# A change to a kernel

A Trainium2 kernel in raw Bass. Each change is traced through the code before it is run; then its result is given, and at the end why.

## The inputs

From the reference program:

~~~python
D_MODEL = 1024
BATCH = 1
SEQ = 512
DEPTH = 2
DEC_BATCH = 8
DEC_SEQ = 16
PAST_LEN = 256
CHUNK = 64
N_HEADS = 8
N_KV_HEADS = 2
HEAD_DIM = 64
GQA_GROUP = N_HEADS // N_KV_HEADS
ATT_WIDTH = N_HEADS * HEAD_DIM
KV_WIDTH = N_KV_HEADS * HEAD_DIM
IDX_HEADS = 8
IDX_DIM = 32
TOPK_MAX = 256
Q_BLOCK = 128
SGU_GROUPS = 4
SGU_CHUNK = 128
SGU_WIDTH = 512
SGU_GDIM = SGU_WIDTH // SGU_GROUPS
N_GROUPS = 4
EXP_PER_GROUP = 8
EXP_TOPK = 2
EXP_HIDDEN = 128
ROPE_THETA = 10000.0
EPS = 1e-6
IN_SPLITS = (ATT_WIDTH, KV_WIDTH, KV_WIDTH, IDX_HEADS * IDX_DIM, IDX_DIM, IDX_HEADS, SGU_WIDTH, SGU_WIDTH, D_MODEL, D_MODEL)
IN_OFFSETS = tuple(int(o) for o in np.cumsum(IN_SPLITS)[:-1])
IN_COLS = int(sum(IN_SPLITS))
kernel_name = 'hybrid_dsa_sgu_hmoe_stream_step'
_drawn_inputs = setup_inputs
def setup_inputs(seed: int = 0) -> dict:
    key = jax.random.key(seed)
    ks = jax.random.split(key, 23)
    def nrm(k, shape, scale):
        return scale * jax.random.normal(k, shape, jnp.float32)
    L, D = DEPTH, D_MODEL
    return {
        'x_prompt': nrm(ks[0], (BATCH, SEQ, D), 1.0),
        'x_sample': nrm(ks[1], (DEC_BATCH, DEC_SEQ, D), 1.0),
        'cache_k': nrm(ks[2], (L, DEC_BATCH, PAST_LEN, N_KV_HEADS, HEAD_DIM), 1.0),
        'cache_v': nrm(ks[3], (L, DEC_BATCH, PAST_LEN, N_KV_HEADS, HEAD_DIM), 1.0),
        'cache_kidx': nrm(ks[4], (L, DEC_BATCH, PAST_LEN, IDX_DIM), 1.0),
        'norm1': 1.0 + nrm(ks[5], (L, D), 0.02),
        'w_in': nrm(ks[6], (L, D, IN_COLS), D ** -0.5),
        'sgu_ln_g': 1.0 + nrm(ks[7], (L, SGU_WIDTH), 0.02),
        'sgu_ln_b': nrm(ks[8], (L, SGU_WIDTH), 0.02),
        'sgu_w': nrm(ks[9], (L, SGU_GROUPS, SGU_CHUNK, SGU_CHUNK), SGU_CHUNK ** -0.5),
        'sgu_b': 1.0 + nrm(ks[10], (L, SGU_GROUPS, SGU_CHUNK), 0.1),
        'w_pa': nrm(ks[11], (L, ATT_WIDTH, D), ATT_WIDTH ** -0.5),
        'w_pb': nrm(ks[12], (L, SGU_WIDTH, D), SGU_WIDTH ** -0.5),
        'w_out': nrm(ks[13], (L, D, D), D ** -0.5),
        'norm2': 1.0 + nrm(ks[14], (L, D), 0.02),
        'w_rg': nrm(ks[15], (L, D, N_GROUPS), D ** -0.5),
        'b_rg': nrm(ks[16], (L, N_GROUPS), 0.01),
        'w_re': nrm(ks[17], (L, D, N_GROUPS * EXP_PER_GROUP), D ** -0.5),
        'b_re': nrm(ks[18], (L, N_GROUPS * EXP_PER_GROUP), 0.01),
        'w_eg': nrm(ks[19], (L, N_GROUPS, EXP_PER_GROUP, D, EXP_HIDDEN), D ** -0.5),
        'w_eu': nrm(ks[20], (L, N_GROUPS, EXP_PER_GROUP, D, EXP_HIDDEN), D ** -0.5),
        'w_ed': nrm(ks[21], (L, N_GROUPS, EXP_PER_GROUP, EXP_HIDDEN, D), EXP_HIDDEN ** -0.5),
        'final_norm': 1.0 + nrm(ks[22], (D,), 0.02),
    }
def setup_inputs(seed=0):
    import zlib
    import numpy as np
    out = dict(_drawn_inputs(seed))
    spreads = {}
    factors = {'sgu_ln_b': 2.982, 'b_rg': 2.946, 'final_norm': 2.816}
    for name, (base, spread) in spreads.items():
        noise = np.random.default_rng([zlib.crc32(name.encode()), seed]).standard_normal(out[name].shape)
        drawn = base * np.exp(spread * noise) if base else spread * noise
        out[name] = jnp.asarray(drawn.astype(out[name].dtype))
    for name, factor in factors.items():
        out[name] = (out[name] * factor).astype(out[name].dtype)
    return out
~~~

## The kernel

This version passes the check below. Parts that the changes do not touch are left out, as marked.

~~~python
from contextlib import ExitStack
import numpy as np
import concourse.bass as bass
from concourse import mybir
F32, I32, U32 = mybir.dt.float32, mybir.dt.int32, mybir.dt.uint32
ALU = mybir.AluOpType
ACT = mybir.ActivationFunctionType
AX = mybir.AxisListType
P = 128
DEPTH, D = 2, 1024
SEQ, STREAMS, FRAMES, PAST = 512, 8, 16, 256
PT = SEQ // P
# ... lines 13 to 15 left out
HEADS, KV, HD = 8, 2, 64
GQ = HEADS // KV
# ... lines 18 to 24 left out
K0, V0, QI0, KI0, WI0 = 512, 640, 768, 1024, 1056
QKV_W = 1064
KW = (QKV_W - K0) // 2
SK0 = (0, QI0)
# ... lines 29 to 32 left out
KEYS = [P * (t + 1) for t in range(PT)] + [PAST + FRAMES]
MB_AT = [sum(KEYS[:t]) for t in range(NT)]
MB_W = sum(KEYS)
NEG = -3.3e38
SEL = -3.4e38
OFF = -1e30
SLOTS = 4
SLOT_W = KD * BLK
# ... lines 41 to 62 left out
assert AT_WIDE + 3 * COLS_T <= sum(KEYS)
NOWHERE = 1e6
(KU, IU, QU, KCU, VU, UU, VCU, SU) = range(8)
# ... lines 66 to 70 left out
UNIT_DMAS = {u: 1 for u in range(16)} | {IU: 3, KCU: 4, VCU: 2, PABU[0]: 4, PABU[1]: 4}
SLOT_OF = [u % SLOTS for u in range(12)] + [SLOTS, 0, 1, 2]
FREED_BY = {12: VCU, 13: GAU[0], 14: GBU[0], 15: PABU[0]} | {u: u - SLOTS for u in range(SLOTS, 12)}
# ... lines 74 to 78 left out
    here = [v for v in LOADED if v % PLACES == i]
    return L * len(here) + len([v for v in here if v <= e])
PER_LAYER = dict(
# ... lines 82 to 88 stand in the diff
    onehot_ready=2, table_psum=1, table_ready=1, sq1_done=5, rs1_ready=5, rs_wide_ready=1)
def prior(name, L):
    return L * PER_LAYER[name]
SG_BANK = (5, 6, 7, 2, 3)
# ... lines 93 to 108 stand in the diff
    ctx = ExitStack()
    with ctx:
        def sb(name, shape):
            return ctx.enter_context(nc.sbuf_tensor(name, shape, F32))
        def sem(name):
            return ctx.enter_context(nc.semaphore(name))
        ctx.enter_context(nc.allow_non_contiguous_dma("small parameters"))
        x = sb("x", [P, NT, D])
        xt = sb("xt", [P, KD, ROWS])
        qkv = sb("qkv", [P, NT, QKV_W])
        uv = sb("uv", [P, 2, NT, BLK])
        ring = sb("ring", [P, SLOTS, SLOT_W])
        att = sb("att", [P, GQ, ROWS])
        sgt = sb("sgt", [P, SG, ROWS])
        mb = sb("mb", [P, MB_W])
        kt = sb("kt", [P, SEQ])
        scr = sb("scr", [P, 2048])
        ident = sb("ident", [P, P])
# ... lines 127 to 133 stand in the diff
        sbias = sb("sbias", [P, 2, SG])
        corner = sb("corner", [P, SG, FRAMES])
        stat = sb("stat", [P, 150])
# ... lines 137 to 139 left out
        more = sb("more", [P, 4096])
        counted = sb("counted", [P, (ALWAYS + 2 * REST) * (EXPERTS + 1)])
# ... lines 142 to 144 left out
        mx, nmx, den, rden = (stat[:, 60 + PBUF * i:60 + PBUF * (i + 1)] for i in range(4))
# ... lines 146 to 152 left out
        kit = att[:, :, :].rearrange("p a b -> p (a b)")[:, 1024:1536]
        kis = att[:, :, :].rearrange("p a b -> p (a b)")[:, 1536:1536 + 2 * KEYS[PT]].rearrange(
            "p (s k) -> p s k", s=2)
# ... lines 156 to 162 stand in the diff
        ks_rep = [sgt_flat[:, 2048:2176], sgt_flat[:, 2176:2304]]
        def score(t):
            return mb[:, MB_AT[t]:MB_AT[t] + KEYS[t]]
# ... lines 166 to 172 stand in the diff
        sgw_flat = [ring[:, SU % SLOTS, 3072 + 512 * i:3584 + 512 * i] for i in range(2)]
        sgw_t = [sgw_flat[i].rearrange("p (g i) -> p g i", g=SG) for i in range(2)]
        def mbv(at, w):
# ... lines 176 to 210 left out
        before = scr[:, 1728:1856]
# ... lines 212 to 245 left out
        banks = [ctx.enter_context(nc.psum_tensor(f"bank{i}", [P, BLK], F32)) for i in range(8)]
        s_const = sem("s_const")
        s_ident = sem("s_ident")
        s_pool = sem("s_pool")
        s_rope = sem("s_rope")
        s_x = [sem(f"s_x{t}") for t in range(NT)]
        s_gain = sem("s_gain")
        more_gains = sem("more_gains")
        s_out = sem("s_out")
        s_fin = sem("s_fin")
        x_in = [sem(f"x_in{q}") for q in range(XBUF)]
        y_out = [sem(f"y_out{z}") for z in range(YBUF)]
        x_over, y_over = sem("x_over"), sem("y_over")
        more_up, more_down, over_rows_ready = sem("more_up"), sem("more_down"), sem("over_rows_ready")
        params, ln_loaded, wr_loaded = sem("params"), sem("ln_loaded"), sem("wr_loaded")
        kv_out, sguv_out = sem("kv_out"), sem("sguv_out")
        slot = [sem(f"slot{i}") for i in range(SLOTS + 1)]
        names = ("rden_ready u_ready ks_rep_done turned_idx unit_done rows_sent sq_done x_new rs_ready xt_psum xt_done "
                 "proj_psum proj_free rope_done rep_done kx_psum kx_done qis_done idx_psum idx_relu idx_used qk_psum "
                 "qk_done s_psum p_raw p_exp p_ready pt_psum pt_done pv_done o_psum o_done ks_psum ks_done qts_done "
# ... lines 266 to 279 stand in the diff
        up_in = [sem(f"up_in{i}") for i in range(PLACES)]
        down_in = [sem(f"down_in{i}") for i in range(PLACES)]
        xd = nc.dram_tensor("xd", (ROWS, XW), F32, kind="Internal").ap()
# ... lines 283 to 290 left out
        def key_scores(at, L):
            t = IDX_TILES[at]
            s = score(t)
            for h in range(IH):
                m = IH * at + h
                nc.vector.wait_ge(idx_relu, prior("idx_relu", L) + m + 1)
                w = qkv[:, t, WI0 + h:WI0 + h + 1]
                r = relu_b[m % 4][:, 0:KEYS[t]]
# ... lines 299 to 305 left out
        def _(sp):
# ... lines 307 to 315 left out
            sp.dma_start(x[:, PT, :], a["x_sample"].rearrange("b t d -> (b t) d")).then_inc(s_x[PT], 16)
            for L in range(DEPTH):
# ... lines 318 to 394 left out
                sp.wait_ge(rs_wide_ready, prior("rs_wide_ready", L) + 1)
# ... lines 396 to 434 left out
            sp.dma_start(o[1].rearrange("b t d -> (b t) d"), x[:, PT, :]).then_inc(s_out, 16)
            sp.wait_ge(s_out, 16 * NT)
        @block.gpsimd
        def _(pool):
            def power(dst, src, scale, ready, n, out_sem, w=NT):
                pool.wait_ge(ready, n)
                pool.tensor_scalar(dst, src, scale, EPS, ALU.mult, ALU.add).then_inc(s_pool, 1)
                pool.wait_ge(s_pool, 1)
                pool.sem_clear(s_pool)
                pool.tensor_tensor(dst, dst, half[:, 0:w], ALU.pow).then_inc(out_sem, 1)
            pool.memset(ident[:, :], 0.0)
            pool.memset(half, -0.5).then_inc(s_pool, 1)
            pool.wait_ge(s_pool, 1)
            pool.sem_clear(s_pool)
            pool.affine_select(out=ident[:, :], in_=ident[:, :], compare_op=ALU.not_equal, fill=1.0,
                               base=0, pattern=[[-1, P]], channel_multiplier=1).then_inc(s_ident, 1)
            pool.dma_start(rope_t[:, :, :], a["rope"].rearrange("t p c -> p t c")).then_inc(s_rope, 16)
# ... lines 452 to 458 stand in the diff
            pool.wait_ge(s_pool, 1)
            pool.affine_select(out=tril[:, :], in_=tril[:, :], compare_op=ALU.is_ge, fill=0.0,
                               base=0, pattern=[[-1, P]], channel_multiplier=1)
            pool.affine_select(out=own[:, :], in_=own[:, :], compare_op=ALU.is_ge, fill=0.0,
                               base=0, pattern=[[-FRAMES, STREAMS]], channel_multiplier=1).then_inc(s_pool, 1)
            pool.wait_ge(s_pool, 2)
            pool.affine_select(out=own[:, :], in_=own[:, :], compare_op=ALU.is_ge, fill=0.0,
                               base=FRAMES - 1, pattern=[[FRAMES, STREAMS]], channel_multiplier=-1).then_inc(s_pool, 1)
            pool.wait_ge(s_pool, 3)
            for b in range(STREAMS):
# ... lines 469 to 475 stand in the diff
            for L in range(DEPTH):
                for t in range(NT):
# ... lines 478 to 484 left out
                for b in range(STREAMS):
                    q = slice(FRAMES * b, FRAMES * (b + 1))
                    pool.dma_start(sbias[q, 1, :], a["sgu_b"][L][:, 0:FRAMES].rearrange("g i -> i g")).then_inc(params, 16)
                    pool.dma_start(corner[q, :, :], a["sgu_w"][L][:, 0:FRAMES, 0:FRAMES].rearrange("g i j -> i g j")).then_inc(params, 16)
                for t in range(NT):
                    pool.wait_ge(turned_idx, prior("turned_idx", L) + t + 1)
                    dst = ki_rep[:, t * P:(t + 1) * P] if t < PT else kis_rep
                    if t == PT:
                        pool.tensor_copy(qis_rep[:, :, :, :],
                                         qkv[:, t, QI0:KI0].rearrange("p (h d) -> p h d", h=IH).unsqueeze(2).broadcast_to([P, IH, 4, ID]))
                    pool.tensor_copy(dst.rearrange("p (c d) -> p c d", c=4),
                                     over(qkv[:, t, KI0:KI0 + ID], 4, 1, [P, 4, ID])).then_inc(rep_done, 1)
                for t in range(NT):
                    pool.wait_ge(rope_done, prior("rope_done", L) + t + 1)
                    for c0, w, n in ((K0, P, 0), (V0, P, 1), (KI0, ID, 2)):
# ... lines 500 to 505 left out
                        pool.dma_start(dst, qkv[:, t, c0:c0 + w]).then_inc(kv_out, 16)
                pool.wait_ge(unit_done, prior("unit_done", L) + SU - SLOTS + 1)
# ... lines 508 to 510 left out
                for g in range(KV):
                    c0 = K0 + HD * g
                    pool.tensor_copy(ks_rep[g].rearrange("p (c d) -> p c d", c=2),
                                     over(qkv[:, PT, c0:c0 + HD], 2, 1, [P, 2, HD])).then_inc(ks_rep_done, 1)
                pool.wait_ge(idx_used, prior("idx_used", L) + IH * len(IDX_TILES))
                for g in range(KV):
                    q = qkv[:, PT, 0:512].rearrange("p (j g d) -> p j g d", g=KV, j=GQ)[:, :, g, :]
                    pool.tensor_copy(q_rep[g].rearrange("p (j c d) -> p j c d", j=GQ, c=2),
                                     q.unsqueeze(2).broadcast_to([P, GQ, 2, HD])).then_inc(rep_done, 1)
# ... lines 520 to 532 left out
                pool.dma_start(o[8][L].rearrange("b t c -> (b t) c"), uv[:, 1, PT, :]).then_inc(sguv_out, 16)
# ... lines 534 to 543 left out
                pool.tensor_copy(rs_wide, rs.unsqueeze(2).broadcast_to([P, NT, XW - D])).then_inc(rs_wide_ready, 1)
# ... lines 545 to 547 left out
                def index(b, w, q):
                    if type(b) is int:
                        return table[:, w, BLOCK_AT[b]:BLOCK_AT[b] + 1]
                    pool.tensor_copy(now[w][q], table[:, w, bass.ds(b, 1)]).then_inc(s_pool, 1)
                    pool.wait_ge(s_pool, 1)
                    pool.sem_clear(s_pool)
# ... lines 554 to 566 left out
                for b in range(NB):
# ... lines 568 to 572 left out
                    if b == OVER_AT - PLACES // 2:
                        pool.wait_ge(over_rows_ready, L + 1)
                        for v in range(ALWAYS):
                            i = (2 * OVER_AT + v) % PLACES
                            for dst, w, landed_sem in ((places[i][0][:, 0:1024], "w_eg", more_up),
                                                       (places[i][0][:, 1024:2048], "w_eu", more_up),
                                                       (places[i][1], "w_ed", more_down)):
                                rows = (a[w].rearrange("l g e f d -> (l g e f) d") if w == "w_ed" else
# ... lines 581 to 594 left out
        def _(pe):
            pe.wait_ge(s_ident, 1)
            idm = ident[:, :]
# ... lines 598 to 614 left out
            for L in range(DEPTH):
# ... lines 616 to 682 left out
                pe.transpose(banks[0][:, 0:P], kis_rep, idm).then_inc(kx_psum, 1)
# ... lines 684 to 717 left out
                pe.wait_ge(rope_done, prior("rope_done", L) + PT)
# ... lines 719 to 726 left out
                pe.wait_ge(qk_done, prior("qk_done", L) + 1 + GQ)
                def stream_keys(g, step):
# ... lines 729 to 735 left out
                    else:
                        pe.wait_ge(ks_rep_done, prior("ks_rep_done", L) + g + 1)
                        pe.wait_ge(ks_done, prior("ks_done", L) + g + 1)
                        mm = pe.transpose(banks[g][:, 0:P], ks_rep[g], idm)
                    mm.then_inc(ks_psum, 1)
                def stream_queries(g):
                    pe.wait_ge(rep_done, prior("rep_done", L) + NT + 1 + g)
                    pe.wait_ge(ks_done, prior("ks_done", L) + 3 + g)
                    for j in range(GQ):
                        mm = pe.transpose(banks[2 + g][:, j * P:(j + 1) * P], q_rep[g][:, j * P:(j + 1) * P], idm)
                    mm.then_inc(ks_psum, 1)
# ... lines 747 to 752 left out
                for g in range(KV):
                    stream_keys(g, 2)
                for g in range(KV):
# ... lines 756 to 758 left out
                for m in range(2):
                    pe.wait_ge(swm_ready, prior("swm_ready", L) + m + 1)
                    pe.wait_ge(ks_done, prior("ks_done", L) + 5 + m)
                    src = unit(SU)[:, 1024 * m:1024 * m + 512]
                    for g in range(SG):
                        mm = pe.transpose(banks[m][:, g * P:(g + 1) * P], src[:, g * P:(g + 1) * P], idm)
                    mm.then_inc(sw_psum, 1)
                proj_job(3 * NT + 4)
                pe.wait_ge(proj_free, prior("proj_free", L) + DENSE_JOBS - 1)
                pe.wait_ge(sw_done, prior("sw_done", L) + 2)
                def logits(p):
# ... lines 770 to 775 stand in the diff
                        if t < PT:
# ... lines 777 to 785 stand in the diff
                        pe.wait_ge(qts_done, prior("qts_done", L) + 2)
                    for n in (2 * p, 2 * p + 1):
                        t, j, g = ATT_UNITS[n]
                        pe.wait_ge(p_ready, prior("p_ready", L) + n + 1)
                        if n >= 2:
                            pe.wait_ge(pt_done, prior("pt_done", L) + n - 1)
                        blocks = range(t + 1) if t < PT else (0, 1, 3)
                        for i, c in enumerate(blocks):
                            mm = pe.transpose(banks[2 + n % 2][:, i * P:(i + 1) * P],
                                              probs[n % PBUF][:, c * P:(c + 1) * P], idm)
                        mm.then_inc(pt_psum, 1)
# ... lines 797 to 803 stand in the diff
                            for h in range(KV):
                                r = slice(HD * h, HD * h + HD)
                                mm = pe.matmul(banks[4][r, j * P:(j + 1) * P], qkv[:, c, V0 + HD * h:V0 + HD * h + HD],
# ... lines 807 to 824 stand in the diff
                logits(0)
                logits(1)
                for p in range(NAP):
                    if p + 2 < NAP:
                        logits(p + 2)
# ... lines 830 to 836 stand in the diff
                def gating(t):
                    pe.wait_ge(ln_done, prior("ln_done", L) + 2 * NT + t + 1)
                    for g in range(SG):
                        mm = pe.matmul(banks[SG_BANK[t]][:, g * P:(g + 1) * P], sgw_t[t // PT][:, g, :],
                                       uv[:, 1, t, g * P:(g + 1) * P], start=True, stop=True)
                    mm.then_inc(sg_psum, 1)
                def gated_across(t):
                    pe.wait_ge(sg_used, prior("sg_used", L) + t + 1)
                    for g in range(SG):
                        mm = pe.transpose(banks[SG_BANK[t]][:, g * P:(g + 1) * P], uv[:, 0, t, g * P:(g + 1) * P], idm)
                    mm.then_inc(sgt_psum, 1)
                for n in range(2 * NT):
# ... lines 849 to 863 left out
                    if n == 0:
# ... lines 865 to 867 left out
                        pe.wait_ge(o_done, prior("o_done", L) + NT)
# ... lines 869 to 947 left out
                def hidden_across(z):
                    pe.transpose(banks[7][:, 0:P], hidden[z], idm).then_inc(ht_psum[L], 1)
# ... lines 950 to 1017 left out
        def _(act):
# ... lines 1019 to 1025 left out
            for L in range(DEPTH):
# ... lines 1027 to 1048 left out
                act.activation(kis[:, :, 0:PAST], banks[0][:, :].rearrange("p (s k) -> p s k", s=2), ACT.Copy).then_inc(kx_done, 1)
                proj_out(2 * NT)
                for i, dst in enumerate((kit, qit[:, 0, :], qit[:, 1, :])):
                    act.wait_ge(kx_psum, prior("kx_psum", L) + i + 2)
                    act.activation(dst, banks[1 + i][:, :], ACT.Copy).then_inc(kx_done, 1)
# ... lines 1054 to 1060 left out
                for at, t in enumerate(IDX_TILES):
                    if at >= 2:
                        proj_out(2 * NT + at)
                    for h in range(IH):
# ... lines 1065 to 1068 left out
                        act.activation(relu_b[m % 4][:, 0:KEYS[t]], banks[m % 4][:, 0:KEYS[t]], ACT.Relu).then_inc(idx_relu, 1)
                proj_out(2 * NT + 4)
                for i, dst in enumerate([kt[:, :]] + [qt[:, j, :] for j in range(GQ)]):
                    act.wait_ge(qk_psum, prior("qk_psum", L) + i + 1)
                    act.activation(dst, banks[i][:, :], ACT.Copy).then_inc(qk_done, 1)
                proj_out(3 * NT)
                def stream_keys(g, step):
                    act.wait_ge(ks_psum, prior("ks_psum", L) + (2 * g + step + 1 if step < 2 else 5 + g))
# ... lines 1077 to 1086 left out
                    ins.then_inc(ks_done, 1)
# ... lines 1088 to 1096 left out
                for m in range(2):
                    act.wait_ge(sw_psum, prior("sw_psum", L) + m + 1)
                    act.activation(sgw_flat[m], banks[m][:, :], ACT.Copy).then_inc(sw_done, 1)
                proj_out(3 * NT + 4)
                def exps(n):
                    t, k = ATT_UNITS[n][0], n % PBUF
                    act.wait_ge(p_raw, prior("p_raw", L) + n // 2 + 1)
                    act.activation(probs[k][:, 0:KEYS[t]], probs[k][:, 0:KEYS[t]], ACT.Exp,
                                   bias=nmx[:, k:k + 1], scale=ATT_SCALE, accum_out=den[:, k:k + 1]).then_inc(p_exp, 1)
                def normalise(n):
                    t, k = ATT_UNITS[n][0], n % PBUF
                    act.wait_ge(rden_ready, prior("rden_ready", L) + n // 2 + 1)
                    act.activation(probs[k][:, 0:KEYS[t]], probs[k][:, 0:KEYS[t]], ACT.Copy,
                                   scale=rden[:, k:k + 1]).then_inc(p_ready, 1)
                def probs_out(n):
# ... lines 1112 to 1118 stand in the diff
                    act.wait_ge(o_psum, prior("o_psum", L) + t + 1)
                    act.activation(att[:, :, t * P:(t + 1) * P],
                                   banks[4][:, :].rearrange("p (j q) -> p j q", j=GQ), ACT.Copy).then_inc(o_done, 1)
                exps(0)
                exps(1)
                for p in range(NAP):
                    if p - 1 in FILL_AT and FILL_AT[p - 1][2] == KD:
                        proj_out(FILL_AT[p - 1][0])
                    if p >= 2 and TILE_OF[p - 2] != TILE_OF[p - 1]:
                        tile_out(TILE_OF[p - 2])
# ... lines 1129 to 1142 left out
                for t in range(NT):
                    act.wait_ge(sgt_psum, prior("sgt_psum", L) + t + 1)
                    act.activation(sgt[:, :, t * P:(t + 1) * P],
                                   banks[SG_BANK[t]][:, :].rearrange("p (g q) -> p g q", g=SG), ACT.Copy).then_inc(sgt_done, 1)
                for n in range(2 * NT):
# ... lines 1148 to 1150 left out
                    for m in range(2):
                        c0 = 1024 * (n % 2) + 512 * m
                        ins = act.activation(scr[:, c0:c0 + 512], banks[4 * (n % 2) + m][:, :], ACT.Sigmoid,
                                             scale=rs1[:, n % NT:n % NT + 1])
                    ins.then_inc(mg_sig, 1)
                for n in range(2 * NT):
                    t, hf = divmod(n, 2)
                    act.wait_ge(mt_psum, prior("mt_psum", L) + n + 1)
                    act.activation(xt[:, 4 * hf:4 * hf + 4, t * P:(t + 1) * P],
                                   banks[n % 4][:, :].rearrange("p (k q) -> p k q", k=4), ACT.Copy).then_inc(mt_done, 1)
# ... lines 1161 to 1168 left out
                def silu(b, q, z):
                    act.wait_ge(gu_psum[L], b + 1)
                    act.activation(hidden[z], banks[2 + z][:, 0:P], ACT.Silu, scale=xin[q][:, D:D + 1]).then_inc(silu_done[L], 1)
                def across_out(b, z):
                    act.wait_ge(ht_psum[L], b + 1)
                    act.activation(hidden_t[z], banks[7][:, 0:P], ACT.Copy).then_inc(ht_ready[L], 1)
# ... lines 1175 to 1201 left out
        def _(dve):
            V = nc.vector
            count, last = [0], {}
            def then(ins):
                count[0] += 1
                ins.then_inc(dve_chain, 1)
                dve.wait_ge(dve_chain, count[0])
# ... lines 1209 to 1238 left out
            def step(t, make, *args, **kwargs):
                dve.wait_ge(dve_chain, last[t])
                make(*args, **kwargs).then_inc(dve_chain, 1)
# ... lines 1242 to 1256 left out
            def tile_route(t, L):
                dve.wait_ge(r_psum, prior("r_psum", L) + t + 1)
                dve.wait_ge(rs_ready, prior("rs_ready", L) + t + 1)
                raw, lg, root = banks[4][:, 36 * t:36 * t + 36], logit[:, t, :], rs[:, t:t + 1]
# ... lines 1261 to 1278 left out
                if t == NT - 1:
                    ins.then_inc(chosen_ready, 1)
                    dve.wait_ge(chosen_ready, prior("chosen_ready", L) + 1)
                    V.nop().then_inc(r_sub, 2)
# ... lines 1283 to 1291 left out
            def dispatch(L):
# ... lines 1293 to 1317 left out
                def place_hots(k):
                    V.tensor_tensor(place_hot[:, NT * k:NT * k + NT, :], over(ids[:, 0:UNITS], NT, 1, units),
                                    pair_at[:, 1, k, :].unsqueeze(2).broadcast_to(units), ALU.is_equal).then_inc(onehot_ready, 1)
# ... lines 1321 to 1336 left out
                V.nop().then_inc(table_ready, 1)
# ... lines 1338 to 1345 left out
                then(V.tensor_reduce(begun_count, begun, AX.X, ALU.add))
                then(V.tensor_scalar(over_expert, begun_count, -1.0, None, ALU.add))
                V.nop().then_inc(experts_known, 1)
                few = [P, ALWAYS, EXPERTS]
                then(V.tensor_tensor(over_hot, over(start[:, 0:EXPERTS], ALWAYS, 1, few),
                                     ids[:, 0:ALWAYS].unsqueeze(2).broadcast_to(few), ALU.is_le))
                V.tensor_scalar(over_none, ids[:, 0:ALWAYS], start[:, EXPERTS:EXPERTS + 1], NOWHERE, ALU.is_ge, ALU.mult)
                then(V.tensor_reduce(over_begun, over_hot, AX.X, ALU.add))
                then(V.scalar_tensor_tensor(over_begun, over_begun, float(P), over_none, ALU.mult, ALU.add))
                V.tensor_scalar(over_rows, over_begun, ids[:, BR:BR + 1], float(P * (EXPERTS * L - 1) - 1),
                                ALU.add, ALU.add).then_inc(over_rows_ready, 1)
                gates(L)
                then(V.tensor_tensor(part, mine, gate.unsqueeze(1).broadcast_to(each), ALU.mult))
                then(V.tensor_reduce(pair_at[:, 2, :, :], part, AX.X, ALU.add))
            dve.wait_ge(s_gain, 16)
            for L in range(DEPTH):
                for t in range(NT if L == 0 else 0):
                    rows_transposed(0, t, L)
# ... lines 1364 to 1369 stand in the diff
                    V.tensor_scalar(qkv[:, t, WI0:QKV_W], qkv[:, t, WI0:QKV_W], IH ** -0.5, None,
                                    ALU.mult).then_inc(turned_idx, 1)
                V.memset(score(0)[:, :], 0.0).then_inc(dve_chain, 1)
                count[0] += 1
                dve.wait_ge(dve_chain, count[0])
                then(V.memset(score(0)[0:64, 64:P], OFF))
                dve.wait_ge(turned_idx, prior("turned_idx", L) + NT)
                def turn_rows(t):
                    dve.wait_ge(proj_free, prior("proj_free", L) + 2 * NT + t + 1)
                    rotate(t, 0, HEADS + KV, HD, rope_t[:, t, 0:HD])
                    V.nop().then_inc(rope_done, 1)
# ... lines 1381 to 1405 left out
                def ln_step(i):
# ... lines 1407 to 1413 left out
                    if i == 2 * NT - 1:
                        V.nop().then_inc(ln_stat, 1)
                def masked_logits(p):
                    t, k = TILE_OF[p], 2 * p % PBUF
                    if p and TILE_OF[p - 1] != t:
                        dve.wait_ge(dve_chain, last[t])
                    for h in range(2):
                        n = 2 * p + h
# ... lines 1422 to 1429 stand in the diff
                            count[0] += 1
                    then(ins)
                    V.tensor_scalar(nmx[:, k:k + 2], mx[:, k:k + 2], -ATT_SCALE, None, ALU.mult).then_inc(p_raw, 1)
                def roots(p):
                    t, k = TILE_OF[p], 2 * p % PBUF
                    dve.wait_ge(p_exp, prior("p_exp", L) + 2 * p + 2)
                    ins = V.reciprocal(rden[:, k:k + 2], den[:, k:k + 2])
                    if t == PT:
                        then(ins)
                        for h in range(2):
# ... lines 1440 to 1446 stand in the diff
                select(1, -2)
# ... lines 1448 to 1455 stand in the diff
                sw = ring[:, SU % SLOTS, :]
                w4 = sw[:, 0:512].rearrange("p (g j) -> p g j", g=SG)
                low = over(tril[:, :], SG, 1, [P, SG, P])
                V.tensor_tensor(w4, w4, low, ALU.mult).then_inc(swm_ready, 1)
                ws = sw[:, 1024:1536].rearrange("p (g b j) -> p g b j", g=SG, b=STREAMS)
                for g in range(SG):
                    ins = V.tensor_tensor(ws[:, g, :, :], over(corner[:, g, :], STREAMS, 1, [P, STREAMS, FRAMES]),
                                          own[:, :].unsqueeze(2).broadcast_to([P, STREAMS, FRAMES]), ALU.mult)
# ... lines 1464 to 1468 left out
                for p in range(NAP):
                    roots(p)
                    if p + 1 < NAP:
# ... lines 1472 to 1477 stand in the diff
                    dve.wait_ge(u_ready, prior("u_ready", L) + t + 1)
                    dve.wait_ge(sg_psum, prior("sg_psum", L) + t + 1)
                    for g in range(SG):
                        u = uv[:, 0, t, g * P:(g + 1) * P]
                        ins = V.scalar_tensor_tensor(u, banks[SG_BANK[t]][:, g * P:(g + 1) * P],
                                                     sbias[:, t // PT, g:g + 1], u, ALU.add, ALU.mult)
                    ins.then_inc(sg_used, 1)
                for n in range(2 * NT):
# ... lines 1486 to 1495 left out
                    V.tensor_tensor(uv[:, c, t, :], t1, t2, ALU.add).then_inc(mg_done, 1)
                dve.wait_ge(more_gains, 48)
                def residual(n):
# ... lines 1499 to 1501 left out
                    V.tensor_tensor(xs, xs, banks[5 + n % 3][:, :], ALU.add).then_inc(xo_done, 1)
# ... lines 1503 to 1596 left out
~~~

## The check

Each version is built for the chip and then run in the instruction-level simulator with its race detector on. The run must end, and the outputs must be finite and agree with the reference within bounds. A version can fail by a data race, a semaphore race, a deadlock, NaN or inf, wrong values, a read of memory that it has not written, or a refusal by the build. The simulator fills memory that was never written with NaN and refuses most reads of bytes that still belong to an earlier tile.

## Change 1, to the kernel above

~~~diff
--- before.py
+++ after.py
@@ -82,7 +82,7 @@
     rden_ready=20, u_ready=5, ks_rep_done=2, turned_idx=5, unit_done=16, rows_sent=1, sq_done=5, x_new=5,
     rs_ready=5, xt_psum=20, xt_done=20, proj_psum=25, proj_free=25, rope_done=5, rep_done=7, kx_psum=7, kx_done=5,
     qis_done=2, idx_psum=32, idx_relu=32, idx_used=32, qk_psum=5, qk_done=5, s_psum=40, p_raw=20, p_exp=40,
-    p_ready=40, pt_psum=40, pt_done=40, pv_done=18, o_psum=5, o_done=5, ks_psum=8, ks_done=6, qts_done=2,
+    p_ready=40, pt_psum=40, pt_done=40, pv_done=20, stream_scores=1, o_psum=5, o_done=5, ks_psum=8, ks_done=6, qts_done=2,
     ln_stat=1, ln_rs=1, ln_done=15, swm_ready=2, sw_psum=2, sw_done=2, sg_psum=5, sg_used=5, sgt_psum=5,
     sgt_done=5, mg_gate=10, mg_proj=10, mg_sig=10, mg_done=10, mt_psum=10, mt_done=10, xo_psum=10, xo_done=10,
     r_psum=5, r_exp=2, r_sub=2, xd_out=96, chosen_ready=1, count_psum=2, need_ready=1, start_psum=1, experts_known=1,
@@ -93,16 +93,14 @@
 PBUF = 4
 LBANK = (0, 1, 5, 6)
 PROMPT_UNITS = [(t, j, g) for t in range(PT) for j in range(GQ) for g in range(KV)]
-STREAM_UNITS = [(PT, j, g) for g in range(KV) for j in range(GQ)]
+STREAM_UNITS = [(PT, s, g) for s in range(4) for g in range(KV)]
 ATT_UNITS = PROMPT_UNITS + STREAM_UNITS
 NPU, NAU = len(PROMPT_UNITS), len(ATT_UNITS)
 NPP, NAP = NPU // 2, NAU // 2
 TILE_OF = [ATT_UNITS[2 * p][0] for p in range(NAP)]
 FILL_AT = {3 * i + h: (DENSE_JOBS + i, 3 * h, min(3 * h + 3, KD)) for i in range(NT) for h in range(3)}
 assert max(FILL_AT) < NPP
-ROUNDS = {1: (-2, [16]), 2: (-1, [12, 2, 2]), 3: (2, [2] * 8), PT: (10, [1, 2, 2, 2, 2])}
-def with_values(p):
-    return p < NPP or (p - NPP) % 2 == 1
+ROUNDS = {1: (-2, [16]), 2: (-1, [12, 2, 2]), 3: (2, [2] * 8), PT: (8, [1, 1, 2, 2, 2, 1])}
 def over(ap, n, axis, shape):
     return ap.unsqueeze(axis).broadcast_to(shape)
 def build(nc, a, o):
@@ -127,7 +125,10 @@
         tril = sb("tril", [P, P])
         rope_t = sb("rope_t", [P, NT, HD + ID])
         quad = sb("quad", [P, 2, P])
-        pair = sb("pair", [P, 4, P])
+        rows_of = sb("rows_of", [P, 4, P])
+        own_half = sb("own_half", [P, 2, FRAMES])
+        own_of = sb("own_of", [P, 4, STREAMS])
+        zero = sb("zero", [P, 1])
         own = sb("own", [P, STREAMS])
         gain = sb("gain", [P, DEPTH, 2, KD])
         rbias = sb("rbias", [P, NG + EXPERTS])
@@ -156,7 +157,7 @@
         sgt_flat = sgt[:, :, :].rearrange("p a b -> p (a b)")
         qis = sgt_flat[:, 0:2048].rearrange("p (s h q) -> p s h q", s=2, h=IH)
         qt = sgt_flat[:, 0:2048].rearrange("p (j r) -> p j r", j=GQ)
-        qts = [more[:, 2048 * g:2048 * g + 2048].rearrange("p (s j q) -> p s j q", s=4, j=GQ) for g in range(KV)]
+        qts = [more[:, 2048 * g:2048 * g + 512].rearrange("p (s r) -> p s r", s=4) for g in range(KV)]
         ki_rep = kt[:, :]
         qis_rep = more[:, 2048:3072].rearrange("p (h c d) -> p h c d", h=IH, c=4)
         kis_rep = more[:, 3072:3200]
@@ -166,7 +167,6 @@
         q_rep = [scr[:, 512 * g:512 * g + 512] for g in range(KV)]
         probs = [scr[:, 512 * i:512 * i + 512] for i in range(PBUF)]
         probs_t = [ring[:, VCU % SLOTS, 2048 + 512 * i:2560 + 512 * i] for i in range(PBUF)]
-        probs_t4 = ring[:, VCU % SLOTS, 2048:2048 + 512 * PBUF].rearrange("p (j c) -> p j c", j=PBUF)
         relu_b = [scr[:, 512 * i:512 * i + 512] for i in range(4)]
         ln_g, ln_b = (ring[:, SU % SLOTS, 2048 + 512 * i:2560 + 512 * i] for i in range(2))
         junk = [scr[:, 0:1024], scr[:, 1024:2048]]
@@ -266,14 +266,14 @@
                  "ln_stat ln_rs ln_done swm_ready sw_psum sw_done sg_psum sg_used sgt_psum sgt_done mg_gate mg_proj "
                  "mg_sig mg_done mt_psum mt_done xo_psum xo_done r_psum r_exp r_sub xd_out chosen_ready count_psum need_ready start_psum "
                  "experts_known onehot_ready table_psum table_ready over_sent dve_chain sq1_done rs1_ready "
-                 "rs_wide_ready").split()
+                 "rs_wide_ready stream_scores").split()
         (rden_ready, u_ready, ks_rep_done, turned_idx, unit_done, rows_sent, sq_done, x_new, rs_ready, xt_psum,
          xt_done, proj_psum, proj_free, rope_done, rep_done, kx_psum, kx_done, qis_done, idx_psum, idx_relu, idx_used,
          qk_psum, qk_done, s_psum, p_raw, p_exp, p_ready, pt_psum, pt_done, pv_done, o_psum, o_done, ks_psum, ks_done,
          qts_done, ln_stat, ln_rs, ln_done, swm_ready, sw_psum, sw_done, sg_psum, sg_used, sgt_psum, sgt_done, mg_gate,
          mg_proj, mg_sig, mg_done, mt_psum, mt_done, xo_psum, xo_done, r_psum, r_exp, r_sub, xd_out, chosen_ready,
          count_psum, need_ready, start_psum, experts_known, onehot_ready, table_psum, table_ready, over_sent, dve_chain, sq1_done, rs1_ready,
-         rs_wide_ready) = [sem(n) for n in names]
+         rs_wide_ready, stream_scores) = [sem(n) for n in names]
         (xin_psum, xin_ready, gu_psum, silu_done, h_done, ht_psum, ht_ready, y_psum, y_ready, over_w) = [[sem(f"{n}{l}") for l in range(DEPTH)] for n in (
             "xin_psum xin_ready gu_psum silu_done h_done ht_psum ht_ready y_psum y_ready over_w").split()]
         combine_in = [[sem(f"combine_in{t}_{k}") for k in range(2)] for t in range(NT)]
@@ -452,7 +452,8 @@
             pool.dma_start(yd[0:P, 0:HD + ID], a["rope"][0]).then_inc(y_over, 16)
             pool.memset(tril[:, :], 1.0)
             pool.memset(quad[:, :, :], 0.0)
-            pool.memset(pair[:, :, :], 0.0)
+            pool.memset(own_half[:, :, :], 0.0)
+            pool.memset(zero[:, :], 0.0)
             pool.memset(own[:, :], 1.0)
             pool.memset(over_sum, 0.0)
             pool.memset(mb[:, 0:P], 0.0).then_inc(s_pool, 1)
@@ -469,7 +470,12 @@
                 q = slice(FRAMES * b, FRAMES * (b + 1))
                 pool.memset(quad[32 * (b % 4):32 * (b % 4) + 32, b // 4, q], 1.0).then_inc(s_pool, 1)
                 pool.wait_ge(s_pool, 4 + 2 * b)
-                pool.memset(pair[64 * (b % 2):64 * (b % 2) + 64, b // 2, q], 1.0).then_inc(s_pool, 1)
+                pool.wait_ge(s_ident, 1)
+                if b < 4:
+                    pool.tensor_copy(rows_of[:, b, :].rearrange("p (j x) -> p j x", j=GQ),
+                                     over(ident[:, 32 * b:32 * b + 32], GQ, 1, [P, GQ, 32])).then_inc(s_pool, 1)
+                else:
+                    pool.memset(own_half[64 * (b % 2):64 * (b % 2) + 64, b % 2, :], 1.0).then_inc(s_pool, 1)
                 pool.wait_ge(s_pool, 5 + 2 * b)
             pool.sem_inc(s_const, 1)
             pool.sem_clear(s_pool)
@@ -770,6 +776,8 @@
                     t = TILE_OF[p]
                     if p >= 2:
                         pe.wait_ge(p_raw, prior("p_raw", L) + p - 1)
+                    if p == NPP:
+                        pe.wait_ge(stream_scores, prior("stream_scores", L) + 1)
                     for n in (2 * p, 2 * p + 1):
                         t, j, g = ATT_UNITS[n]
                         out = banks[LBANK[n % 4]][:, 0:KEYS[t]]
@@ -777,9 +785,8 @@
                             r = slice(HD * g, HD * g + HD)
                             mm = pe.matmul(out, qt[r, j, t * P:(t + 1) * P], kt[r, 0:KEYS[t]], start=True, stop=True)
                         else:
-                            for s in range(4):
-                                mm = pe.matmul(out, qts[g][:, s, j, :], qkv[:, s, SK0[g]:SK0[g] + KEYS[t]],
-                                               start=(s == 0), stop=(s == 3))
+                            pe.matmul(out, qts[g][:, j, :], qkv[:, j, SK0[g]:SK0[g] + KEYS[t]], start=True, stop=False)
+                            mm = pe.matmul(out, rows_of[:, j, :], score(PT), start=False, stop=True)
                         mm.then_inc(s_psum, 1)
                 def probs_transposes(p):
                     if p == 0:
@@ -797,7 +804,7 @@
                 def values(p):
                     t, j, g = ATT_UNITS[2 * p]
                     pe.wait_ge(pt_done, prior("pt_done", L) + 2 * p + 2)
-                    if p and TILE_OF[p - 1] != t or p == NPP + 1:
+                    if p and TILE_OF[p - 1] != t:
                         pe.wait_ge(o_done, prior("o_done", L) + t)
                     if t < PT:
                         for c in range(t + 1):
@@ -807,18 +814,26 @@
                                                probs_t[(2 * p + h) % PBUF][:, c * P:(c + 1) * P],
                                                start=(c == 0), stop=(c == t))
                     else:
-                        r = slice(HD * g, HD * g + HD)
-                        if g == 0:
+                        if p == NPP:
                             wait_unit(VCU)
                         vc = unit(VCU)[:, 0:2048].rearrange("p (b t c) -> p b t c", b=STREAMS, t=2)
-                        o4 = banks[4][r, :].rearrange("p (j q) -> p j q", j=GQ)
-                        pe.matmul(o4, qkv[:, PT, V0 + HD * g:V0 + HD * g + HD], probs_t4[:, :, 2 * P:3 * P], start=True, stop=False)
-                        for b in range(STREAMS):
-                            for h in range(2):
-                                q0 = FRAMES * b
-                                mm = pe.matmul(o4[:, :, q0:q0 + FRAMES], vc[:, b, h, r],
-                                               probs_t4[:, :, h * P + q0:h * P + q0 + FRAMES], start=False,
-                                               stop=(b == STREAMS - 1 and h == 1))
+                        rows = slice(32 * j, 32 * j + 32)
+                        for h in range(KV):
+                            r = slice(HD * h, HD * h + HD)
+                            o4 = banks[4][r, :].rearrange("p (j q) -> p j q", j=GQ)
+                            pe.matmul(o4[:, :, rows], qkv[:, PT, V0 + HD * h:V0 + HD * h + HD],
+                                      probs_t[(2 * p + h) % PBUF][:, 2 * P:3 * P].rearrange("p (j x) -> p j x", j=GQ),
+                                      start=True, stop=False)
+                        for c in range(2):
+                            for half_ in range(2):
+                                for h in range(KV):
+                                    r = slice(HD * h, HD * h + HD)
+                                    o4 = banks[4][r, :].rearrange("p (j q) -> p j q", j=GQ)
+                                    q0 = 32 * j + FRAMES * c
+                                    past = probs_t[(2 * p + h) % PBUF][:, half_ * P:(half_ + 1) * P].rearrange(
+                                        "p (j c i) -> p j c i", j=GQ, c=2)
+                                    mm = pe.matmul(o4[:, :, q0:q0 + FRAMES], vc[:, 2 * j + c, half_, r], past[:, :, c, :],
+                                                   start=False, stop=(c == 1 and half_ == 1))
                     mm.then_inc(pv_done, 1)
                     if p == NAP - 1 or TILE_OF[p + 1] != t:
                         pe.drain().then_inc(o_psum, 1)
@@ -830,7 +845,7 @@
                     probs_transposes(p)
                     if p in FILL_AT:
                         fill(p)
-                    if p >= 1 and with_values(p - 1):
+                    if p >= 1:
                         values(p - 1)
                 values(NAP - 1)
                 pe.drain().then_inc(unit_done, 1)
@@ -1112,7 +1127,7 @@
                     t = ATT_UNITS[n][0]
                     act.wait_ge(pt_psum, prior("pt_psum", L) + n + 1)
                     if n >= PBUF:
-                        act.wait_ge(pv_done, prior("pv_done", L) + (n // 2 - 1 if n // 2 <= NPP + 1 else NPP + 1))
+                        act.wait_ge(pv_done, prior("pv_done", L) + n // 2 - 1)
                     w = KEYS[t] if t < PT else 3 * P
                     act.activation(probs_t[n % PBUF][:, 0:w], banks[2 + n % 2][:, 0:w], ACT.Copy).then_inc(pt_done, 1)
                 def tile_out(t):
@@ -1364,6 +1379,11 @@
                 if L == 0:
                     dve.wait_ge(s_rope, 16)
                     dve.wait_ge(s_const, 1)
+                    then(V.memset(own_of[:, :, :], 0.0))
+                    for s in range(4):
+                        ins = V.tensor_reduce(own_of[:, s, 2 * s:2 * s + 2], own[:, :].rearrange("p (s c) -> p c s", c=2),
+                                              AX.X, ALU.add)
+                    then(ins)
                 for t in range(NT):
                     dve.wait_ge(proj_free, prior("proj_free", L) + NT + t + 1)
                     rotate(t, QI0, IH + 1, ID, rope_t[:, t, HD:HD + ID])
@@ -1422,8 +1442,10 @@
                         dve.wait_ge(s_psum, prior("s_psum", L) + n + 1)
                         if n >= PBUF:
                             dve.wait_ge(pt_psum, prior("pt_psum", L) + n - PBUF + 1)
-                        ins = V.tensor_tensor_reduce(out=probs[k + h][:, 0:KEYS[t]], in0=banks[LBANK[n % 4]][:, 0:KEYS[t]],
-                                                     in1=score(t), scale=1.0, scalar=NEG, op0=ALU.add, op1=ALU.max,
+                        raw = banks[LBANK[n % 4]][:, 0:KEYS[t]]
+                        ins = V.tensor_tensor_reduce(out=probs[k + h][:, 0:KEYS[t]], in0=raw,
+                                                     in1=score(t) if t < PT else zero[:, :].broadcast_to([P, KEYS[PT]]),
+                                                     scale=1.0, scalar=NEG, op0=ALU.add, op1=ALU.max,
                                                      accum_out=mx[:, k + h:k + h + 1])
                         if h == 0:
                             ins.then_inc(dve_chain, 1)
@@ -1440,7 +1462,7 @@
                             ins = V.scalar_tensor_tensor(probs[k + h][:, 3 * P:4 * P].rearrange("p (b i) -> p b i", b=STREAMS),
                                                          over(probs[k + h][:, PAST:PAST + FRAMES], STREAMS, 1, [P, STREAMS, FRAMES]),
                                                          rden[:, k + h:k + h + 1],
-                                                         own[:, :].unsqueeze(2).broadcast_to([P, STREAMS, FRAMES]),
+                                                         own_of[:, ATT_UNITS[2 * p + h][1], :].unsqueeze(2).broadcast_to([P, STREAMS, FRAMES]),
                                                          ALU.mult, ALU.mult)
                     ins.then_inc(rden_ready, 1)
                 turn_rows(PT)
@@ -1448,8 +1470,9 @@
                 for g in range(KV):
                     dve.wait_ge(ks_psum, prior("ks_psum", L) + 7 + g)
                     for s in range(4):
-                        ins = V.tensor_tensor(qts[g][:, s, :, :], banks[2 + g][:, :].rearrange("p (j q) -> p j q", j=GQ),
-                                              over(pair[:, s, :], GQ, 1, [P, GQ, P]), ALU.mult)
+                        ins = V.tensor_tensor(qts[g][:, s, :].rearrange("p (j x) -> p j x", j=GQ),
+                                              banks[2 + g][:, :].rearrange("p (j q) -> p j q", j=GQ)[:, :, 32 * s:32 * s + 32],
+                                              over(own_half[:, :, :].rearrange("p c i -> p (c i)"), GQ, 1, [P, GQ, 32]), ALU.mult)
                     ins.then_inc(qts_done, 1)
                 dve.wait_ge(params, 16 * 19 * L + 16 * 19)
                 dve.wait_ge(slot[SLOT_OF[SU]], landed(SU, L))
@@ -1472,6 +1495,9 @@
                         masked_logits(p + 1)
                     for t in (2, 3, PT):
                         select(t, p)
+                    if p == ROUNDS[PT][0] + len(ROUNDS[PT][1]) - 1:
+                        dve.wait_ge(dve_chain, last[PT])
+                        V.nop().then_inc(stream_scores, 1)
                     if p < 2 * NT:
                         ln_step(p)
                 for t in range(NT):
~~~

### Trace

1. The diff, in order.
- PER_LAYER: `pv_done` 18 to 20, new `stream_scores=1`.
- STREAM_UNITS become (PT, s, g); ROUNDS[PT] becomes `(8, [1, 1, 2, 2, 2, 1])`; `with_values` is removed.
- SBUF: `pair` goes; `rows_of`, `own_half`, `own_of`, `zero` arrive.
- `qts` shrinks to [P, 4, 128] per g; `probs_t4` goes; one semaphore is added.
- Pool prologue: memsets of `own_half` and `zero`, copies into `rows_of`.
- PE: `logits` waits on `stream_scores` and adds the mask by a second matmul; `values` runs for each stream pair in bank 4.
- ACT: the `pv_done` wait in `probs_out`.
- DVE: `own_of`, `masked_logits`, `roots`, the `qts` writes, the nop on `stream_scores`.

2. Unit counts. Prompt units are 4·4·2 = 32 and stream units 4·2 = 8, so NAU = 40, NPP = 16, NAP = 20 as before. Pairs 16 to 19 are s = 0..3, each with g = 0 and 1. Every pair now runs `values`, so `pv_done` rises 20 times a layer, matching the constant. `s_psum`, `p_ready`, `pt_psum` still rise 40 times. `stream_scores` rises once a layer.

3. Prologue semaphore. Three increments precede the loop. Each b adds two, on either arm of `if b < 4`, and the waits 4+2b and 5+2b match; the last is 19. `pool.wait_ge(s_ident, 1)` follows Pool's own affine_select, already waited on by PE the same way, so it is met. `ident[:, 32 * b:32 * b + 32]` for b = 0..3 covers columns 0..127. For b = 4..7 `own_half` gets halves 0, 1, 0, 1, the repeats with the same value. The first memsets stand before the mb memset that increments `s_pool`. Does that increment cover them? The GPSIMD queue is FIFO, but the Trainium skill warns that the Q7 cores are not synchronised with one another. Each core keeps its own partitions here, so a core reaches its share of the mb memset after its share of `zero` and `own_half`, and completion joins all eight. This closes.

4. Visibility to readers. DVE waits `s_const` in layer 0, after all of this, before using `own`, `own_half` and `zero`. PE reads `rows_of` only after `stream_scores`, which DVE raises later still. Closed by that wait.

5. `own_of`. A memset under `then` is waited on. The reduction over `"p (s c) -> p c s"` gives, for row p, the sum over s of own[p, 2s+c]. Row p has own = 1 only at p//16 = 2j + c, so the result is 1 at its own c. It goes to columns 2s and 2s+1 of block s. Output [P, 2], input [P, 2, 4], reduced on X: legal. The fourth reduction passes through `then`, and the first reader comes many waited instructions later.

6. `qts`. Out [P, 4, 32], in0 from PSUM bank 2+g columns 32s..32s+31 of each j, in1 `own_half` flattened to 32 and broadcast over j. One PSUM input, one SBUF input. For c = 0 the rows 64..127 become zero. Key tile `qkv[:, s, ...]` was formerly paired with `pair[64 * (b % 2)..., b // 2, q]`, so stream 2s+c sits in half c: consistent. Extents are 512 words at 0 and at 2048 in `more`, inside the old extents.

7. `logits` values. lhsT `qts[g][:, s, :]` is [128,128], rhs 272 wide, output 272 fp32 in one bank. The second matmul computes out[32j+x, k] = score[32s+x, k], which is the query row's mask. start then no start in one bank and the same columns, so it accumulates. Could 0 times a mask value give NaN? The named constants OFF = -1e30 and SEL = -3.4e38 are finite, and the old code added `score(t)` directly, followed by exp. The mask formation in `select` is left out; the printed constants give no infinity.

8. Is `score(PT)` final when PE reads it? ROUNDS[PT] now runs p = 8..13, total 9 rounds as before (1+2+2+2+2). The nop fires at 8+6-1 = 13, after `select(PT, 13)` and a wait on `last[PT]`, the same value that `masked_logits` trusts on a tile change. Later writes to that mb range from DVE follow waits on `s_psum` in `masked_logits`, so PE has finished by then.

9. Deadlock. PE issues logits(16) at its p = 14, after transposes(13) and values(12). It needs `p_raw` 15, given by masked_logits(14) at DVE p = 13, and then `stream_scores`, also at DVE p = 13. DVE p = 13 needs roots(13) and logits(14), issued at PE p = 12; its `pt_psum` need is 29-4+1 = 26, i.e. transposes(12). All precede the PE wait. At DVE p = 14 masked_logits(15) needs `pt_psum` 28, from transposes(13), also already issued. No cycle.

10. Rounds overlap. Tile 3 runs p = 2..9, so PT now shares p = 8 and 9 with it; formerly the ranges were disjoint. Does `select` use one top-eight scratch for both? Its body is left out. `select(3, p)` is issued wholly before `select(PT, p)` on one in-order engine, and `step` waits on `last[t]`, so each tile's own read after write is waited on. A shared scratch would leave only an overwrite after an earlier read on that same FIFO engine. This stays a residual risk without a printed fault.

11. `masked_logits`. in0 is PSUM, in1 is `zero` [P,1] broadcast to [P, 272] in SBUF. Shapes agree, and the maximum now includes the mask through PSUM. The rest is unchanged. `roots` uses own_of[:, s, :], putting the frame probabilities at columns 16(2s+c)+i only, which after transposition are the token rows of `qkv[:, PT, V0...]`.

12. `values`. For s = 2, `rows` is 64..95. The first matmul writes [64, 4, 32] with start=True; later ones write [64, 4, 16] at q0 = 64 and 80, all inside the columns just set. Unit 2p+h has g = h, matching V columns 64h. `vc[:, 2j+c, half_, r]` is [128, 64]; `past[:, :, c, :]` is [128, 4, 16]. h = 0 and 1 are in different quadrants. start=True at s = 1 clears bits across bank 4, but the s = 0 columns are complete and only bits, not data, are cleared (the Trainium skill's PSUM page). No group is broken.

13. Ordering in bank 4. values(16) at PE p = 17 waits `o_done` 4. ACT runs tile_out(3) at its p = 17, after `o_psum` from values(15) at PE p = 16. This is the pattern of values(4) and tile_out(0), one tile later. `wait_unit(VCU)` runs once, at p = 16, before the first `vc` read.

14. `probs_t` reuse. Unit n overwrites the buffer of pair n//2-2, whose values make `pv_done` n//2-1. For n = 38 that is 18, reached by values(17) at PE p = 18, before transposes(19) matter. This closes.

15. Space. `rows_of` replaces `pair` byte for byte (2048 B); the additions are 128 + 128 + 4 B before padding. The printed tensors come to about 209,000 B without `counted`, so little room is left, but ALWAYS and REST are left out and the total cannot be formed.

16. Forecast. No printed line yields a fault. Remaining risks are the tight space and the hidden `select` scratch. The riskiest new access is PE's read of `score(PT)`, closed by `dve.wait_ge(dve_chain, last[PT])` before the `stream_scores` increment. A pass is expected.

Verdict before the run: it passes the check (chance of passing: 82 in 100).

### Result

The version passed the check. It also gave the right result on a Trainium2 chip.

## Why change 1 passed

A near version failed with a data race:

~~~text
PsumBankConflict: PSUM bank conflict (core 0): PE WRITE(bank4) and the earlier PE WRITE(bank4) both use PSUM bank 4, partitions 0-31, and nothing orders them: the earlier instruction is PE instruction #580 and engine PE is only synchronized with PE instructions through #579. PSUM collision: two Tensor Engine matmuls from different row tiles (stationary operands at SBUF partitions 0 and 32, tiling mode 32x64) write the same PSUM bank quadrant (partitions 0-63 and 0-63) without ordering. The PE array runs different row tiles of one tiling mode concurrently; on trn2 this is NRT error 1004 (PSUM_COLLISION) at 4 or more fp32 columns per matmul and silently wrong sums at 1-2 columns.
[cut]
~~~

From that version to this one (the hunks that bear on the fault; 2 others are left out):

~~~diff
--- before.py
+++ after.py
@@ -797,10 +797,8 @@
                         if n >= 2:
                             pe.wait_ge(pt_done, prior("pt_done", L) + n - 1)
-                        for c in range(t + 1 if t < PT else 2):
-                            mm = pe.transpose(banks[2 + n % 2][:, c * P:(c + 1) * P],
+                        blocks = range(t + 1) if t < PT else (0, 1, 3)
+                        for i, c in enumerate(blocks):
+                            mm = pe.transpose(banks[2 + n % 2][:, i * P:(i + 1) * P],
                                               probs[n % PBUF][:, c * P:(c + 1) * P], idm)
-                        if t == PT:
-                            mm = pe.matmul(banks[2 + n % 2][32 * j:32 * j + 32, 2 * P:3 * P],
-                                           probs[n % PBUF][:, 3 * P:3 * P + 32], idm, start=True, stop=True)
                         mm.then_inc(pt_psum, 1)
                 def values(p):
@@ -824,6 +822,6 @@
                             r = slice(HD * h, HD * h + HD)
                             o4 = banks[4][r, :].rearrange("p (j q) -> p j q", j=GQ)
-                            pe.matmul(o4[:, :, rows], qkv[rows, PT, V0 + HD * h:V0 + HD * h + HD],
-                                      probs_t[(2 * p + h) % PBUF][rows, 2 * P:3 * P].rearrange("p (j x) -> p j x", j=GQ),
+                            pe.matmul(o4[:, :, rows], qkv[:, PT, V0 + HD * h:V0 + HD * h + HD],
+                                      probs_t[(2 * p + h) % PBUF][:, 2 * P:3 * P].rearrange("p (j x) -> p j x", j=GQ),
                                       start=True, stop=False)
                         for c in range(2):
@@ -1385,5 +1380,9 @@
                     dve.wait_ge(s_rope, 16)
                     dve.wait_ge(s_const, 1)
-                    then(V.tensor_reduce(own_two[:, :], own[:, :].rearrange("p (s c) -> p c s", c=2), AX.X, ALU.add))
+                    then(V.memset(own_of[:, :, :], 0.0))
+                    for s in range(4):
+                        ins = V.tensor_reduce(own_of[:, s, 2 * s:2 * s + 2], own[:, :].rearrange("p (s c) -> p c s", c=2),
+                                              AX.X, ALU.add)
+                    then(ins)
                 for t in range(NT):
                     dve.wait_ge(proj_free, prior("proj_free", L) + NT + t + 1)
@@ -1461,9 +1460,8 @@
                         then(ins)
                         for h in range(2):
-                            two = [P, 2, FRAMES]
-                            ins = V.scalar_tensor_tensor(probs[k + h][:, 3 * P:3 * P + 32].rearrange("p (b i) -> p b i", b=2),
-                                                         over(probs[k + h][:, PAST:PAST + FRAMES], 2, 1, two),
+                            ins = V.scalar_tensor_tensor(probs[k + h][:, 3 * P:4 * P].rearrange("p (b i) -> p b i", b=STREAMS),
+                                                         over(probs[k + h][:, PAST:PAST + FRAMES], STREAMS, 1, [P, STREAMS, FRAMES]),
                                                          rden[:, k + h:k + h + 1],
-                                                         own_two[:, :].unsqueeze(2).broadcast_to(two),
+                                                         own_of[:, ATT_UNITS[2 * p + h][1], :].unsqueeze(2).broadcast_to([P, STREAMS, FRAMES]),
                                                          ALU.mult, ALU.mult)
                     ins.then_inc(rden_ready, 1)
~~~

The easiest place to break is the first stream matmul of `values` in bank 4. All four `s` values write the same partitions there: 0-63 for `h = 0`, 64-127 for `h = 1`. The passing line takes `qkv[:, PT, ...]` and `probs_t[...][:, 2 * P:3 * P]`, so contraction covers all 128 partitions. Every printed matmul of `values` into bank 4 then uses the full row range, and no two of them come from different row tiles.

The near version contracted over `qkv[rows, PT, ...]` and `probs_t[...][rows, ...]`, with `rows` starting at 0, 32, 64, 96. The message names stationary operands at 0 and 32, mode 32x64, output partitions 0-63: likely the `h = 0` matmuls of s = 0 and s = 1; it does not name the source lines. The rule, on the skill's PSUM page and in the message, is that different row tiles of one tiling mode may not write one bank quadrant unordered, and queue order does not prevent it.

Full contraction stays correct because `own_of` is zeroed outside columns 2s and 2s+1. `roots` therefore writes zeros for other streams' tokens, and block 3 is transposed whole.

Prompt `logits` also use row slices (`qt[r, ...]`, starts 0 and 64). Even units take banks 0 and 5, odd units 1 and 6, so the two row tiles never share a bank.

The trace in hindsight. The forecast was right. Step 12 came nearest: it checked columns, quadrants and clearing in bank 4, but never asked which row tile each matmul uses, the hazard the near version met. Steps 5 and 11 show that the other streams' probabilities are zero, which makes the full contraction exact.

False: step 13, "one tile later". The compared change of tile is 0 to 1 at pair 4; this one is 3 to 4 at pair 16, three tiles later. Its order still holds.

The pass settles step 10's shared-scratch doubt and step 15's space doubt for this build. Steps 7, 8, 10 and 15 met left-out lines.

To carry over. When a change slices the contraction partitions of matmuls that write one PSUM bank, list each stationary operand's start partition and extent, and check that no two row tiles of one tiling mode write the same bank quadrant without a wait or an explicit drain between them.
